# A change to a kernel

A Trainium2 kernel in Tile. Each change is traced through the code before it is run; then its result is given, and at the end why.

## The inputs

From the reference program:

~~~python
D_MODEL = 1024
BATCH = 1
SEQ = 1024
DEPTH = 2
N_META = 16
CHUNK = 64
N_PAD = (-N_META) % CHUNK
DN_HEADS = 4
DN_HEAD_DIM = 128
DN_WIDTH = DN_HEADS * DN_HEAD_DIM
SC_GROUPS = 4
SC_WIDTH = D_MODEL - DN_WIDTH
MIX_WIDTH = DN_WIDTH + SC_WIDTH
DN_CONV = 3
SC_CONV = 3
D_FF = ((-(-8 * D_MODEL // 3) + 255) // 256) * 256
RMS_EPS = 1e-6
L2_EPS = 1e-6
IN_SIZES = (3 * DN_WIDTH, DN_WIDTH, 2 * DN_HEADS, 2 * DN_HEADS, SC_WIDTH, SC_WIDTH, SC_WIDTH)
IN_WIDTH = 4 * DN_WIDTH + 4 * DN_HEADS + 3 * SC_WIDTH
kernel_name = "hymba_gdn_shortconv_encoder"
_drawn_inputs = setup_inputs
def setup_inputs(seed: int = 0) -> dict:
    key = jax.random.key(seed)
    ks = jax.random.split(key, 16)
    f32 = jnp.float32
    x = jax.random.normal(ks[0], (BATCH, SEQ, D_MODEL), f32)
    meta_tokens = jax.random.normal(ks[1], (N_META, D_MODEL), f32)
    norm1_w = 1.0 + 0.01 * jax.random.normal(ks[2], (DEPTH, D_MODEL), f32)
    w_in = jax.random.normal(ks[3], (DEPTH, D_MODEL, IN_WIDTH), f32) * D_MODEL ** -0.5
    conv_qkv_w = jax.random.normal(ks[4], (DEPTH, DN_CONV, 3 * DN_WIDTH), f32) * DN_CONV ** -0.5
    a_log = jnp.log(jax.random.uniform(ks[5], (DEPTH, 2, DN_HEADS), f32, minval=1.0, maxval=16.0))
    dt = jnp.exp(jax.random.uniform(ks[6], (DEPTH, 2, DN_HEADS), f32,
                                    minval=math.log(1e-3), maxval=math.log(1e-1)))
    dt_bias = dt + jnp.log(-jnp.expm1(-dt))
    dn_norm_w = 1.0 + 0.01 * jax.random.normal(ks[7], (DEPTH, DN_HEAD_DIM), f32)
    sc_conv_w = jax.random.normal(ks[8], (DEPTH, SC_CONV, SC_WIDTH), f32) * SC_CONV ** -0.5
    w_out = jax.random.normal(ks[9], (DEPTH, MIX_WIDTH, D_MODEL), f32) * MIX_WIDTH ** -0.5
    norm2_w = 1.0 + 0.01 * jax.random.normal(ks[10], (DEPTH, D_MODEL), f32)
    w_gate_up = jax.random.normal(ks[11], (DEPTH, D_MODEL, 2 * D_FF), f32) * D_MODEL ** -0.5
    w_down = jax.random.normal(ks[12], (DEPTH, D_FF, D_MODEL), f32) * D_FF ** -0.5
    final_norm_w = 1.0 + 0.01 * jax.random.normal(ks[13], (D_MODEL,), f32)
    return {"x": x, "meta_tokens": meta_tokens, "norm1_w": norm1_w, "w_in": w_in,
            "conv_qkv_w": conv_qkv_w, "a_log": a_log, "dt_bias": dt_bias,
            "dn_norm_w": dn_norm_w, "sc_conv_w": sc_conv_w, "w_out": w_out,
            "norm2_w": norm2_w, "w_gate_up": w_gate_up, "w_down": w_down,
            "final_norm_w": final_norm_w}
def setup_inputs(seed=0):
    import zlib
    import numpy as np
    out = dict(_drawn_inputs(seed))
    spreads = {}
    factors = {'meta_tokens': 2.865,
     'norm1_w': 3.116,
     'dn_norm_w': 8.0,
     'norm2_w': 6.153,
     'final_norm_w': 5.486}
    for name, (base, spread) in spreads.items():
        noise = np.random.default_rng([zlib.crc32(name.encode()), seed]).standard_normal(out[name].shape)
        drawn = base * np.exp(spread * noise) if base else spread * noise
        out[name] = __import__('jax').numpy.asarray(drawn.astype(out[name].dtype))
    for name, factor in factors.items():
        out[name] = (out[name] * factor).astype(out[name].dtype)
    return out
~~~

## The kernel

This version passes the check below. Parts that the changes do not touch are left out, as marked.

~~~python
from contextlib import ExitStack
import concourse.bass as bass
import concourse.tile as tile
from concourse import mybir
from concourse._compat import with_exitstack
F32 = mybir.dt.float32
F32R = mybir.dt.float32r
BF16 = mybir.dt.bfloat16
AF = mybir.ActivationFunctionType
ALU = mybir.AluOpType
DEPTH = 2
D = 1024
KT = 8
NMETA = 16
L = 1040
H = 4
HD = 128
FT = 22
# ... lines 19 to 32 left out
def trunk(ctx: ExitStack, tc: tile.TileContext, xT, w_in, w_ba, w_out, w_gu, w_dn,
          par_d, alog_d, dtb_d, cst_d, eye_d, out):
    nc = tc.nc
    sb = ctx.enter_context(tc.tile_pool(name="sb", bufs=1))
    wp = ctx.enter_context(tc.tile_pool(name="wp", bufs=3))
    dram = ctx.enter_context(tc.tile_pool(name="dram", bufs=1, space=bass.MemoryType.DRAM))
    psp = ctx.enter_context(tc.tile_pool(name="psp", bufs=2, space=bass.MemoryType.PSUM))
    cnt = [0]
    def nm(p):
        cnt[0] += 1
        return f"{p}_{cnt[0]}"
    def big(tag, dt=F32):
        return sb.tile([128, 4, L], dt, tag=tag, name=nm(tag))
    def row(tag, dt=F32, bufs=1):
        return sb.tile([128, L], dt, tag=tag, bufs=bufs, name=nm(tag))
    def t2k(tag):
        return sb.tile([128, 4, 128], F32, tag="ck2", bufs=5, name=nm(tag))
    def c4k(tag="c"):
        return sb.tile([128, L], F32, tag="c", bufs=2, name=nm(tag))
    def bank(tag):
        return psp.tile([128, 512], F32, tag=tag, bufs={"acc": 3, "a": 1, "f": 2, "b": 2}[tag], name=nm("p" + tag))
    def pa():
        return bank("a")
# ... lines 56 to 62 left out
    def after(ins, prev):
        if prev is not None:
            tc.add_manual_dep(ins.ins, prev.ins.name, dep, reason="order")
        return ins
    def at_prio(p):
        tc.cur_priority = p
    mm = nc.tensor.matmul
    act = nc.scalar.activation
    tt = nc.vector.tensor_tensor
    stt = nc.vector.scalar_tensor_tensor
    ts = nc.vector.tensor_scalar
    ptt = nc.gpsimd.tensor_tensor
    dma = nc.sync.dma_start
    adma = nc.scalar.dma_start
# ... lines 77 to 98 left out
    def wsplit(src, hi, lo, raw=None):
        kk = src.shape[1]
# ... lines 101 to 105 left out
    def wload(src, nk):
        res = []
        step = min(nk, WK)
        for k0 in range(0, nk, step):
            kk = min(step, nk - k0)
# ... lines 111 to 117 left out
    ends_ = []
    def dense(ws, xs, chunks, evac, pool=None, order=None):
        for (n0, n1) in chunks:
            n = n1 - n0
            ps = (pool or pacc)()
            K = len(xs)
# ... lines 124 to 149 left out
        return stt(out=xl, in0=h, scalar=wcol, in1=xh.bitcast(F32), op0=ALU.mult, op1=ALU.subtract)
    def add_sq(h, ss, first, add=nc.vector.tensor_tensor, dve=False, prev=None):
# ... lines 152 to 168 left out
    def finish_bc(ss, n0, n1, dst, ps=None, r=None):
        e = (n1 - n0) // 4
        sums = ps is None
        ps = bank("a") if sums else ps
# ... lines 173 to 176 left out
        nc.vector.reciprocal(out=r, in_=r)
# ... lines 178 to 182 left out
    S = [(("a0", "a1", "a2"), "a3"), (("b0", "b1", "b2"), "b3")]
    def new_x(tags):
        (t0, t1, t2), r = tags
        A, B, C = big(t0, F32R), big(t1, F32R), big(t2, F32R)
# ... lines 187 to 203 left out
        for m0, m1 in groups:
# ... lines 205 to 223 left out
        return tt(out=sqs[i], in0=hv[m], in1=hv[m], op=ALU.mult)
    def first_sums():
        order = (0, 4, 1, 5, 2, 6, 3, 7)
        for i0 in (0, 2, 4, 6):
            ready = [square(i, order[i]) for i in (i0, i0 + 1)]
            for i in (i0, i0 + 1):
                for j in range(4):
                    one = mm(fps[32 * j:32 * j + 32, 0:260], ones[:, 0:32], sqs[i][:, 260 * j:260 * j + 260], start=(i == 0), stop=(i == KT - 1), skip_group_check=True)
# ... lines 232 to 234 left out
    ident = sb.tile([128, 128], F32, name="ident")
# ... lines 236 to 245 left out
    tt(out=sel2, in0=ident[:, 0:16], in1=ident[:, 32:48], op=ALU.add)
    for j in (2, 3):
        tt(out=sel2, in0=sel2, in1=ident[:, 32 * j:32 * j + 16], op=ALU.add)
# ... lines 249 to 256 left out
    for l in range(DEPTH):
        last = l == DEPTH - 1
        X, Y = S[l % 2], S[1 - l % 2]
# ... lines 260 to 262 left out
        base = tc.cur_priority
# ... lines 264 to 278 left out
        def conv(src, dst, wc, prev=None):
            after(act(out=dst, in_=src, func=AF.Copy, scale=pcol(wc + 1)), prev)
            stt(out=dst[:, 1:L], in0=src[:, 0:L - 1], scalar=pcol(wc), in1=dst[:, 1:L], op0=ALU.mult, op1=ALU.add)
            stt(out=dst[:, 0:L - 1], in0=src[:, 1:L], scalar=pcol(wc + 2), in1=dst[:, 0:L - 1], op0=ALU.mult, op1=ALU.add)
        szd = dram.tile([4, 128, L], F32, name=nm("szd"))
        yd = dram.tile([4, 128, L], F32, name=nm("yd"))
        vkd = dram.tile([9, 128, 2, 512], F32, name=nm("vkd"))
        aqd = dram.tile([9, 2, 128, 512], F32, name=nm("aqd"))
        gd = dram.tile([72, 128], F32, name=nm("gd"))
        rnd = dram.tile([8, L], F32, name=nm("rnd"))
        od = dram.tile([9, 128, 512], F32, name=nm("od"))
        hd = dram.tile([KT, 128, L], F32, name=nm("hd"))
        m0d = dram.tile([2, 2, 4, 16, 16], F32, name=nm("m0d"))
        rsd = [dram.tile([4, 260], F32, name=nm("rsd")) for _ in range(2)]
        off = sb.tile([128, 2, 128], F32, tag="off", name=nm("off"))
        dma(off.rearrange("p a b -> p (a b)"), cst_d[:, C_NF:C_NF + 256])
        gt = big("P0")
# ... lines 296 to 303 left out
        def gate_rows():
            for (n0, n1) in FULL:
                ps = pacc()
                for k in range(KT):
                    j = k % 4
                    mm(ps[32 * j:32 * j + 32, :n1 - n0], wb[:, k, :], hrows[k][:, n0:n1], start=(k < 4), stop=(k > 3), skip_group_check=True)
                act(out=bat[:, n0:n1], in_=ps[:, :n1 - n0], func=AF.Copy)
        def gates():
            tt(out=bat, in0=bat, in1=rstd, op=ALU.mult)
            ps = bank("b")
            for c in range(9):
                s0 = 0 if c == 0 else 16 + 128 * (c - 1)
                mm(ps[:, c * 16:(c + 1) * 16], bat[:, s0:s0 + 128], sel2, start=True, stop=True)
            def small(n):
                return sb.tile([128, 2, 9, 4], F32, tag=n, name=nm(n))
            def fl(t):
                return t.rearrange("p a b c -> p (a b c)")
            g, negG, nGb, negE, gl, bkd = (small(n) for n in ("g", "negG", "nGb", "negE", "gl", "bkd"))
# ... lines 322 to 324 left out
            for d in range(2):
                tt(out=sv[0][:, 36 * d:36 * d + 36].rearrange("p (c h) -> p c h", c=9), in0=psv[:, :, 1, 4 * d:4 * d + 4],
                   in1=dtb[:, l, 4 * d:4 * d + 4].unsqueeze(1).to_broadcast([128, 9, 4]), op=ALU.add)
                ts(out=sv[0][:, 72 + 36 * d:108 + 36 * d].rearrange("p (c h) -> p c h", c=9), in0=psv[:, :, 0, 4 * d:4 * d + 4], scalar1=-1.0, scalar2=None, op0=ALU.mult)
            act(out=sv[1], in_=sv[0], func=AF.Abs)
            act(out=sv[1], in_=sv[1], func=AF.Exp, scale=-1.0)
            ts(out=sv[2], in0=sv[1], scalar1=2.0, scalar2=None, op0=ALU.add)
            nc.vector.reciprocal(out=sv[2], in_=sv[2])
            tt(out=sv[1], in0=sv[1], in1=sv[2], op=ALU.mult)
            tt(out=sv[2], in0=sv[1], in1=sv[1], op=ALU.mult)
            ts(out=sv[3], in0=sv[2], scalar1=1.0 / 17.0, scalar2=None, op0=ALU.mult)
            for q in (15, 13, 11, 9, 7, 5, 3):
                stt(out=sv[3], in0=sv[3], scalar=1.0 / q, in1=sv[2], op0=ALU.add, op1=ALU.mult)
            stt(out=sv[3], in0=sv[3], scalar=1.0, in1=sv[1], op0=ALU.add, op1=ALU.mult)
            ts(out=sv[0], in0=sv[0], scalar1=0.0, scalar2=None, op0=ALU.max)
            stt(out=sv[0], in0=sv[3], scalar=2.0, in1=sv[0], op0=ALU.mult, op1=ALU.add)
            nA = scr[:, 600:608]
            act(out=nA, in_=alog[:, l, :], func=AF.Exp)
            ts(out=nA, in0=nA, scalar1=-1.0, scalar2=None, op0=ALU.mult)
            for d in range(2):
                tt(out=g[:, d], in0=sv[0][:, 36 * d:36 * d + 36].rearrange("p (c h) -> p c h", c=9),
                   in1=nA[:, 4 * d:4 * d + 4].unsqueeze(1).to_broadcast([128, 9, 4]), op=ALU.mult)
                ts(out=g[:, d, 0, :], in0=g[:, d, 0, :], scalar1=mask16, scalar2=None, op0=ALU.mult)
            psG = bank("b")
            for d in range(2):
                mm(psG[:, 36 * d:36 * d + 36], (utri, ltri)[d], fl(g)[:, 36 * d:36 * d + 36], start=True, stop=True)
            mm(psG[:, 72:144], ones, fl(g), start=True, stop=True)
            ts(out=fl(negG), in0=psG[:, 0:72], scalar1=-1.0, scalar2=None, op0=ALU.mult)
            psT = bank("b")
            nc.tensor.transpose(psT[0:72, 0:128], fl(negG), ident)
            grows = gt[0:72, 2, 0:128]
            nc.vector.tensor_copy(grows, psT[0:72, 0:128])
            dma(gd, grows)
            tt(out=fl(nGb), in0=fl(negG), in1=sv[0][:, 72:144], op=ALU.subtract)
            act(out=fl(negE), in_=psG[:, 0:72], func=AF.Exp)
            ts(out=fl(negE), in0=fl(negE), scalar1=-1.0, scalar2=None, op0=ALU.mult)
# ... lines 361 to 366 stand in the diff
        def normalise(dst, l2, r):
            r4 = row(Y[1] + "f")[:, 0:260]
            act(out=r4, in_=l2[:, 0:260], func=AF.Sqrt, scale=1.0, bias=epsc)
            nc.vector.reciprocal(out=r4, in_=r4)
            for h in range(H):
                qdma(rnd[r + h].rearrange("(a c) -> a c", a=4), r4.rearrange("(a b) c -> a b c", b=32)[:, h, :])
            for h in range(H):
                bc = c4k("bc")
                qdma(bc, rnd[r + h].partition_broadcast(128))
                tt(out=dst[:, h, :], in0=dst[:, h, :], in1=bc, op=ALU.mult)
        def k_out(c, prev):
            n = 16 if c == 0 else 128
# ... lines 379 to 394 stand in the diff
        metas = []
        def chunk_g(c):
            if not Pd:
                Pd.extend(sb.tile([128, 4 * L], F32, tag=f"P{d}", name=nm("P")) for d in range(2))
                Pv.extend(p[:, 0:4096].rearrange("p (q i) -> p q i", i=128) for p in Pd)
                p_ = sb.tile([128, 4 * L], F32, tag=Y[0][2], name=nm("ptm"))
                ptm.extend(p_[:, 512 * i:512 * i + 512].rearrange("p (h i) -> p h i", h=4) for i in range(8))
            n, s0 = span(c)
            for d in (dirs0 if c == 0 else (0, 1)):
                gr = ptm[(2 * c + d) % 8]
                adma(gr[0:n, :, 0:n], gd[36 * d + 4 * c:36 * d + 4 * c + 4, 0:n].partition_broadcast(n))
# ... lines 406 to 430 stand in the diff
                            r0, r1, a0, a1 = (0, s, s, 16) if d == 0 else (s + 1, 16, 0, s + 1)
                            sh = [4, r1 - r0, a1 - a0]
# ... lines 433 to 452 stand in the diff
            tile_ = big(Y[0][2]).rearrange("p a b -> p (a b)")
            inv["W"], inv["X"] = tile_[:, 0:2048], tile_[:, 2048:4096]
            W, Xi = (inv[n].rearrange("p (d a b) -> p d a b", d=2, a=32) for n in "WX")
            dg = [c4k("x")[:, 0:1024].rearrange("p (a b) -> p a b", a=32) for _ in range(2)]
            for d in range(2):
                dma(Xi[:, d], eye_d)
                for b in range(4):
                    act(out=dg[d][B[b]], in_=Pv[d][B[b], :, B[b]], func=AF.Copy)
                nc.vector.transpose(out=W[:, d] if d == 0 else W[:, d].rearrange("p r c -> p c r"), in_=dg[d].rearrange("p q i -> p i q"))
        def substitute():
            W, Xi = (inv[n].rearrange("p (d a b) -> p d a b", d=2, a=32) for n in "WX")
            Tm = c4k("Tm")
            for j in range(0, 31):
# ... lines 466 to 468 left out
                tt(out=Xi[:, :, j + 1:32, 0:j + 1], in0=Xi[:, :, j + 1:32, 0:j + 1], in1=t, op=ALU.subtract)
        def invert():
# ... lines 471 to 473 left out
            for d in range(2):
                rows, cols = (Xi[:, d], Xi[:, d].rearrange("p i c -> p c i"))[::1 - 2 * d]
                nc.vector.transpose(out=XB[d].rearrange("p q c -> p c q"), in_=cols)
                nc.vector.transpose(out=ZB[:, d].rearrange("p q i -> p i q"), in_=rows)
                for b in range(4):
                    act(out=Pv[d][B[b], :, B[b]], in_=ZB[B[b], d], func=AF.Copy)
# ... lines 480 to 483 left out
            for d, f, s in (pairs[0], pairs[2]):
                fo, so = 32 * (f % 2), 32 * (s % 2)
                nc.vector.tensor_copy(XF[B[f], :, fo:fo + 32], XB[d][B[f]])
                nc.vector.tensor_copy(XF[B[s], :, so:so + 32], XB[d][B[s]])
                nc.vector.memset(XF[B[f], :, so:so + 32], 0.0)
            halves = [slice(0, 16), slice(16, 32)]
            H64 = [slice(0, 64), slice(64, 128)]
            kw = dict(start=True, stop=True, skip_group_check=True)
            def view(t, c):
                return t.rearrange("p (q c) -> p q c", c=c)
            def first():
                pss = [view(bank("f"), 32) for _ in halves]
                def turn(q):
                    out = []
                    for i in range(2):
                        out += [mm(pss[i][B[s ^ 2 * i], q, :], Pv[d][B[f], 16 * i + q, B[s]], XB[d][B[f], 16 * i + q, :], **kw) for (d, f, s) in pairs]
                    return out
                low(lambda: [turn(q) for q in range(16)][0][0], True)
                act(out=QS[:, halves[0], :], in_=pss[0], func=AF.Copy, scale=-1.0)
                act(out=QS[H64[0], halves[1], :], in_=pss[1][H64[1]], func=AF.Copy, scale=-1.0)
                act(out=QS[H64[1], halves[1], :], in_=pss[1][H64[0]], func=AF.Copy, scale=-1.0)
            def second_third(qs):
                ps2, ps3 = (view(bank(t), 32) for t in "bf")
                def turn(q):
                    out = [mm(ps2[B[f], q - qs.start, :], QS[B[s], q, :], Pv[d][B[s], q, B[s]], **kw) for (d, f, s) in pairs]
                    return out + [mm(ps3[B[s], q - qs.start, :], Pv[d][B[s], q, B[s]], QS[B[s], q, :], **kw) for (d, f, s) in (pairs[0], pairs[2])]
                low(lambda: [turn(q) for q in range(qs.start, qs.stop)][0][0], True)
                for d, f, s in (pairs[0], pairs[2]):
                    fo = 32 * (f % 2)
                    nc.vector.tensor_copy(XF[B[s], qs, fo:fo + 32], ps3[B[s]])
                for i, (d, f, s) in enumerate(pairs):
                    if i % 2:
                        act(out=Pv[d][B[f], qs, B[s]], in_=ps2[B[f]], func=AF.Copy)
                    else:
                        nc.vector.tensor_copy(Pv[d][B[f], qs, B[s]], ps2[B[f]])
            eights = [slice(8 * i, 8 * i + 8) for i in range(4)]
            def fourth():
                pss = [view(bank("fb"[i % 2]), 64) for i in range(4)]
                def turns(i):
                    out = []
                    for q in range(8):
                        for j in (i, i + 1):
                            for d in range(2):
                                F_, S_ = H64[d], H64[1 - d]
                                out.append(mm(pss[j][S_ if j == i else F_, q, :], Pv[d][F_, 8 * j + q, S_], XF[F_, 8 * j + q, :], **kw))
                    return out
                low(lambda: [turns(i) for i in (0, 2)][0][0], True)
                for j in range(4):
                    if j % 2 == 0:
                        act(out=XS[:, eights[j], :], in_=pss[j], func=AF.Copy, scale=-1.0)
                    else:
                        act(out=XS[H64[0], eights[j], :], in_=pss[j][H64[1]], func=AF.Copy, scale=-1.0)
                        ts(out=XS[H64[1], eights[j], :], in0=pss[j][H64[0]], scalar1=-1.0, scalar2=None, op0=ALU.mult)
            def fifth():
                pss = [view(bank("fb"[i % 2]), 64) for i in range(4)]
                def turns(i):
                    out = []
                    for q in range(8):
                        for j in (i, i + 1):
                            for d in range(2):
                                F_, S_ = H64[d], H64[1 - d]
                                out.append(mm(pss[j][F_ if j == i else S_, q, :], XS[S_, 8 * j + q, :], Pv[d][S_, 8 * j + q, S_], **kw))
                    return out
                low(lambda: [turns(i) for i in (0, 2)][0][0], True)
                for j in range(4):
                    for d in range(2):
                        F_, S_ = H64[d], H64[1 - d]
                        to, ps = Pv[d][F_, eights[j], S_], pss[j][F_ if j % 2 == 0 else S_]
                        if d == 0:
                            act(out=to, in_=ps, func=AF.Copy)
                        else:
                            nc.vector.tensor_copy(to, ps)
            return [first, None, lambda: second_third(halves[0]), lambda: second_third(halves[1]), None, fourth, None, fifth]
        l2s = {}
        def sums(which, q, sq_):
            if which not in l2s:
                l2s[which] = bank("f")
            for j, (n0, n1) in enumerate([(260 * j, 260 * j + 260) for j in range(4)]):
                one = mm(l2s[which][32 * j:32 * j + 32, :n1 - n0], sel[:, 3 - q:35 - q], sq_[:, n0:n1], start=(q == 0), stop=(q == 3), skip_group_check=True)
                if j == 0:
                    after(one, last_mm[0])
            if q == 3 and which == "k":
                normalise(KTt, l2s["k"], 4)
            elif q == 3:
                query_lengths(l2s["q"])
        def query_lengths(l2):
            r4 = t2k("r4").rearrange("p a b -> p (a b)")[:, 0:260]
# ... lines 571 to 585 stand in the diff
            act(out=buf, in_=row_, func=AF.Square)
            jobs.append(lambda: sums(which, q, buf))
        seq = (4, 5, 6, 7, 0, 1, 2, 3)
        opened = []
        gate_weights()
        if l > 0:
            gate_rows()
        if l == 0:
            opened = [trow(), trow()]
            ws = [pre.pop(4), pre.pop(5)]
            for n0n1 in FULL:
                for t, w, pool in zip(opened, ws, (None, lambda: bank("f"))):
                    dense(w, x, [n0n1], to_row_late(t), pool)
                    if n0n1[1] == L and pool is None:
                        first_sums()
                        gate_rows()
        for pos, i in enumerate(seq):
            hh = pos % 4
            if pos == 2:
                evp[0] = base - 60000
# ... lines 606 to 614 left out
            dst = (QT if i < 4 else KTt)[:, hh, :]
            if l == 0 and pos == 0:
                pre[seq[2]] = wload(w_in[l, seq[2]], KT)
            conv(t, dst, P_CV + 3 * i, whi_done[0] if l == 0 and pos == 0 else None)
            if i >= 4:
                lengths("k", hh, dst, t)
            if pos == 2:
                g, negG, nGb, negE, gl, bkd = gates()
# ... lines 623 to 628 left out
        for hh in range(4):
            lengths("q", hh, QT[:, hh, :], c4k("sq"))
# ... lines 631 to 635 left out
        mmp[0] = base + 1000000
        def z_tile(m):
            t = trow()
            inproj(12 + m, to_row(t), chunks=ochunks)
            t = t[:, o0:L]
            act(out=t, in_=t, func=AF.Silu)
            ts(out=t, in0=t, scalar1=pcol(P_DN), scalar2=None, op0=ALU.mult)
            dma(szd[m][:, o0:L], t)
        def low(f, hold=False):
            here = tc.cur_priority
            at_prio(mmp[0])
            one = f()
            if hold:
                after(one, last_mm[0])
            mmp[0] = tc.cur_priority
            at_prio(here)
# ... lines 652 to 665 stand in the diff
                    low(lambda: nc.tensor.transpose(ps[:, c * 128:(c + 1) * 128], vt[:, 128 * c:128 * c + 128], ident))
                act(out=vt, in_=ps, func=AF.Copy)
                adma(vkd[c0:c0 + 4, :, 0, i * 128:(i + 1) * 128].rearrange("c p e -> p c e"), vt.rearrange("p (c e) -> p c e", c=4))
        ca = [0, 1, 8, 2, 7, 3, 6, 4, 5]
        for i in range(4):
            t = trow()
            inproj(8 + i, to_row(t))
            v = trow() if i % 2 == 0 else row(Y[1] + "f")
            conv(t, v, P_CV + 3 * (8 + i))
            act(out=v, in_=v, func=AF.Silu)
            jobs.extend([lambda i=i, v=v, c0=c0: v_store(i, v, c0) for c0 in (0, 1, 5)])
        def sc_tile(i):
# ... lines 678 to 697 left out
        for j, q in enumerate((4, 5, 0, 6, 7, 1, 2, 3)):
# ... lines 699 to 710 left out
        top = tc.cur_priority
        rec = sb.tile([128, 4 * L], F32, tag=Y[0][2], name=nm("rec"))
        O = QT
        St = [t2k("S") for _ in range(2)]
        qso = [t2k("qs") for _ in range(2)]
        vvs = [c4k("vv") for _ in range(2)]
        bk = [[bank("f"), bank("f")], [bank("b"), bank("b")]]
        fin = row(Y[1] + "f")
        nfin = [0]
        done = set()
        read = {}
        def v4(t, p=128):
# ... lines 723 to 742 stand in the diff
                opened[0] = ph
            def gm(*args, **kw):
                one = mm(*args, **kw)
                if opened[0] is not None and tied:
                    after(one, ready[1 - d].get(opened[0]) if tied == 1 else ends[1 - d])
                if opened[0] == "A":
                    after(one, behind)
                opened[0] = None
                ends[d] = one
                return one
            vv = vvs[d]
            vn, vs = v4(vv[:, 0:512]), v4(vv[:, 512:1024])
            if first:
                r = V
            else:
                ks = b0
                group("A")
                for h in range(H):
                    gm(ks[0:n, h, :], KTt[:, h, s0:s0 + n], St[d][:, h, :], start=True, stop=True)
# ... lines 762 to 770 stand in the diff
                for h in range(H):
                    act(out=qs[0:n, h, :], in_=b1[0:n, h, :], func=AF.Copy, scale=negE[0:n, d, c, h:h + 1])
            yield
            vr = b1
            group("B")
            for h in range(H):
                gm(vr[0:n, h, :], Zs[h], r[0:n, h, :], start=True, stop=True)
# ... lines 778 to 832 stand in the diff
                act(out=pt[0:n, h, :], in_=o[:, h, :], func=AF.Square, accum_out=st[0:n, h:h + 1])
            stt(out=st[0:n], in0=st[0:n], scalar=1.0 / HD, in1=g[0:n, 0, c, :], op0=ALU.mult, op1=ALU.add)
            act(out=st[0:n], in_=st[0:n], func=AF.Sqrt)
            nc.vector.reciprocal(out=st[0:n], in_=st[0:n])
            tt(out=o, in0=o, in1=st[0:n].unsqueeze(2).to_broadcast([n, 4, 128]), op=ALU.mult)
            for h in range(H):
                nc.tensor.transpose(pt[:, h, 0:n], o[:, h, :], ident[0:n, 0:n])
            tt(out=O[:, :, s0:s0 + n], in0=pt[:, :, 0:n], in1=sz, op=ALU.mult)
# ... lines 841 to 847 stand in the diff
                    at_prio(prios[i])
                    try:
                        next(one)
                    except StopIteration:
                        steps[i] = None
                    prios[i] = tc.cur_priority
                if None in steps:
                    steps = []
        at_prio(top + 300000)
        mmp[0] = base + 2000000
        chunks = ochunks
        hb = [big(X[0][0]), big(X[0][1])]
# ... lines 860 to 863 left out
        for i in range(4):
# ... lines 865 to 867 left out
            yt.append(t)
            ys.append((yh[:, i, :], row(X[1], F32R, 3) if i < 3 else row(X[1] + "f", F32R)))
        for j, (n0, n1) in enumerate(chunks):
            for t, (hi, lo) in zip(yt, ys):
                after(act(out=hi[:, n0:n1], in_=t[:, n0:n1], func=AF.Copy), read.get((1, 2)) if j and not last else None)
                tt(out=lo[:, n0:n1], in0=t[:, n0:n1], in1=hi[:, n0:n1].bitcast(F32), op=ALU.subtract)
        def add_h(m, then=None):
            def f(ps, n0, n1):
                tt(out=hr[m][:, n0:n1], in0=ps, in1=hr[m][:, n0:n1], op=ALU.add)
                if then is not None:
# ... lines 878 to 888 left out
        oh, ol = (sb.tile([128, 4, L], F32R, tag=f"P{d}", name=nm("o")) for d in range(2))
# ... lines 890 to 893 left out
        for (n0, n1) in hcut[0] + hcut[1]:
            for h in range(H):
                act(out=oh[:, h, n0:n1], in_=O[:, h, n0:n1], func=AF.Copy)
                tt(out=ol[:, h, n0:n1], in0=O[:, h, n0:n1], in1=oh[:, h, n0:n1].bitcast(F32), op=ALU.subtract)
        os_ = [(oh[:, h, :], ol[:, h, :]) for h in range(H)]
        def half(ap, z):
            v = ap.rearrange("p (g e) -> p g e", g=4) if len(ap.shape) == 2 else ap.rearrange("p k (g e) -> p k g e", g=4)
            s = slice(1, 3) if z == 0 else slice(0, 4, 3)
            return v[:, s, :] if len(ap.shape) == 2 else v[:, :, s, :]
        at_prio(base + 3000000)
        evp[0], wpr[0] = base + 2100000, base + 2200000
        ss = row("rstd")
        def out_part(z, m):
            dense(wload(w_out[l, m, :, 0:4, :], 4), os_, hcut[z], add_h(m), pwide)
            v, sv = half(hr[m][:, o0:L], z), half(ss[:, o0:L], z)
            if m == 0:
                act(out=sv, in_=v, func=AF.Square)
            else:
                sq = c4k("sq")[:, 0:NB].rearrange("p (g e) -> p g e", g=2)
                act(out=sq, in_=v, func=AF.Square)
# ... lines 914 to 919 left out
        def t_split(T, src, z, k0):
            hi, lo = (t[:, k0:k0 + 2, :].rearrange("p k (g e) -> p k g e", g=2) for t in T)
            s = half(src[:, k0:k0 + 2, o0:L], z)
            act(out=hi, in_=s, func=AF.Copy)
            tt(out=lo, in0=s, in1=hi.bitcast(F32), op=ALU.subtract)
# ... lines 925 to 929 left out
        def t_sum(k, z, src, col, other, op=ALU.subtract):
            stt(out=hx(k, z), in0=src, scalar=col, in1=other, op0=ALU.mult, op1=op)
        ad = dram.tile([FT, 128, L], F32, name=nm("ad"))
        ring = [None]
        wn = [0]
        def wslot(early=False):
            i = 0 if early else wn[0] % 7
            wn[0] += not early
            if i in (0, 2, 4):
                return tuple(wp.tile([128, WK, 128], F32R, tag=t, name=nm(t)) for t in ("whi", "wlo"))
# ... lines 940 to 943 left out
        def w_op(src, early=False):
# ... lines 945 to 954 left out
        CW = E if E * 4 > 1024 else NB
        NJ = NB // CW
        def prod(ps, w, t, j, first, stop=True, prev=None):
            nk = w[0].shape[1]
            for k in range(nk):
                cs = slice(CW * j, CW * j + CW)
                th, tl = (t[0][k], t[1][k]) if isinstance(t[0], list) else (t[0][:, k, :], t[1][:, k, :])
                one = mm(ps[:, :CW], w[0][:, k, :], th[:, cs], start=first and k == 0, stop=False, skip_group_check=True)
# ... lines 963 to 965 left out
                one = mm(ps[:, :CW], w[1][:, k, :], th[:, cs], start=False, stop=stop and k == nk - 1, skip_group_check=True)
# ... lines 967 to 984 left out
        def early_weights(i):
            f, q = EARLY[i]
            A = raw4("raw")
# ... lines 988 to 998 left out
        ts(out=npar, in0=par[:, l * P_L + P_N2:l * P_L + P_N2 + 4], scalar1=-1.0, scalar2=None, op0=ALU.mult)
# ... lines 1000 to 1057 left out
        at, read_out = [0], {}
        def behind(ins):
# ... lines 1060 to 1081 left out
        def s_sum(which, n):
            S = s_raw(n)
# ... lines 1084 to 1087 left out
        def s_under(f):
            adds = []
            for i, n in enumerate({18: range(0, 4), 19: range(4, 8), 20: (8, 9), 21: (10, 11)}.get(f, ())):
                S = s_raw(n)
# ... lines 1092 to 1135 left out
        def b_load(fh, z, i):
            to = b_room()
# ... lines 1138 to 1193 left out
        TB, us, rows, gate = {}, [], [], []
# ... lines 1195 to 1235 left out
        for f in range(FT):
# ... lines 1237 to 1269 left out
            end = f == FT - 1
# ... lines 1271 to 1298 left out
            def block():
                P = [pbank(), ps["c", 1] if NJ == 2 else pbank(), ps["c", 0]]
# ... lines 1301 to 1399 left out
        def last_weights(m):
            if not fin_w:
                fin_w.append(flat(Y[0][2], F32R)[:, 0:4096].rearrange("p (m k e) -> p m k e", m=8, k=4))
                rows = [row(Y[1], F32R, 3) for _ in range(3)] + [row(Y[1] + "f", F32R)]
# ... lines 1404 to 1415 left out
        for u, (p, b, m) in enumerate(UNITS):
# ... lines 1417 to 1432 left out
            for j in range(NJ):
                ps = bks[p == "P2", m, j]
                cs = slice(CW * j, CW * j + CW)
                for k in range(3):
                    th, tl = t_slot(3 * (u // 4) + k)
                    st = p in ("P2", "P5", "P1") and b == 0 and k == 0
                    en = b == NBK - 1 and k == 2
                    one = mm(ps[:, :CW], wh[:, k, :], th[:, cs], start=st, stop=False, skip_group_check=True)
# ... lines 1441 to 1516 left out
        for base in (2576, 3088, 2064):
# ... lines 1518 to 1550 left out
def kernel(**inputs):
# ... lines 1552 to 1557 left out
    for name in _NAMES:
        arrays[f"in_{name}"] = lay[name]
        args.append(nc.dram_tensor(f"in_{name}", lay[name].shape, mybir.dt.from_np(lay[name].dtype), kind="ExternalInput").ap())
    args.append(nc.dram_tensor("out_0", (8, 128, 1024), F32, kind="ExternalOutput").ap())
# ... lines 1562 to 1566 left out
~~~

## The check

Each version is built for the chip and then run in the instruction-level simulator with its race detector on. The run must end, and the outputs must be finite and agree with the reference within bounds. A version can fail by a data race, a semaphore race, a deadlock, NaN or inf, wrong values, a read of memory that it has not written, or a refusal by the build. The simulator fills memory that was never written with NaN and refuses most reads of bytes that still belong to an earlier tile. Tile gives a tile its slot at its first write; tiles of one tag take their slots in the order in which the code first writes them, while other ready work may be reordered; a deadlock over slots is found when the kernel is built.

## Change 1, to the kernel above

~~~diff
--- before.py
+++ after.py
@@ -361,6 +361,9 @@
             tt(out=fl(bkd), in0=psG[:, 72:144], in1=fl(nGb), op=ALU.add)
             act(out=fl(bkd), in_=fl(bkd), func=AF.Exp)
             act(out=fl(gl), in_=psG[:, 72:144], func=AF.Exp)
+            m0_col(0, bkd[:, 0, 0, :])
+            if not last:
+                m0_col(1, negE[:, 1, 0, :])
             return g, negG, nGb, negE, gl, bkd
         kq = {"q": big(Y[0][1]), "k": big(Y[0][0])}
         QT, KTt = kq["q"], kq["k"]
@@ -379,16 +382,27 @@
             s0 = 0 if c == 0 else 16 + 128 * (c - 1)
             ps = pa()
             for h in range(H):
-                after(nc.tensor.transpose(ps[0:n, h * 128:(h + 1) * 128], KTt[:, h, s0:s0 + n], ident), prev if h == 0 else None)
+                after(nc.tensor.transpose(ps[:, h * 128:(h + 1) * 128], KTt[:, h, s0:s0 + 128], ident), prev if h == 0 else None)
+            n = max(n, 32)
             kt = t2k("kt")
             act(out=kt[0:n].rearrange("p a b -> p (a b)"), in_=ps[0:n], func=AF.Copy)
             adma(vkd[c, 0:n, 1, :], kt[0:n].rearrange("p a b -> p (a b)"))
-        at0 = [sb.tile([16, 4, 16], F32, tag=f"at0{d}", name=nm("at0")) for d in range(2)]
-        P0 = [sb.tile([16, 4, 16], F32, tag=f"P0{d}", name=nm("P0")) for d in range(2)]
+        at0 = [sb.tile([128, 32], F32, tag=f"at0{d}", name=nm("at0")) for d in range(2)]
+        Z0 = [sb.tile([128, 32], F32, tag=f"Z0{d}", name=nm("Z0")) for d in range(2)]
+        m0 = sb.tile([128, 3], F32, tag="m0", name=nm("m0"))
+        nc.vector.memset(m0, 1.0)
+        for d in range(2):
+            nc.vector.memset(at0[d], 0.0)
+            nc.vector.memset(Z0[d], 0.0)
+        def pack(to, src):
+            for h in range(H):
+                dma(to[32 * h:32 * h + 16, :], src[h])
+        def m0_col(i, src):
+            for h in range(H):
+                act(out=m0[32 * h:32 * h + 16, i:i + 1], in_=src[0:16, h:h + 1], func=AF.Copy)
         dirs0 = [0] if last else [0, 1]
         dtd = dram.tile([9, 2, 128, 512], F32, name=nm("dtd"))
         Pd, Pv = [], []
-        Z0 = P0
         def span(c):
             return (16, 0) if c == 0 else (128, 16 + 128 * (c - 1))
         ptm = []
@@ -406,25 +420,27 @@
                 for h in range(H):
                     stt(out=gr[0:n, h, 0:n], in0=gr[0:n, h, 0:n], scalar=nGb[0:n, d, c, h:h + 1], in1=off[0:n, d, 0:n], op0=ALU.subtract, op1=ALU.add)
                 act(out=gr[0:n, :, 0:n], in_=gr[0:n, :, 0:n], func=AF.Exp, scale=-1.0)
-                adma(dtd[c, d].rearrange("p (h i) -> p h i", h=4)[0:n, :, 0:n], gr[0:n, :, 0:n])
+                if c > 0 or not last:
+                    adma(dtd[c, d].rearrange("p (h i) -> p h i", h=4)[0:n, :, 0:n], gr[0:n, :, 0:n])
         def chunk_p(c):
             n, s0 = span(c)
             kk = bank("b").rearrange("p (h i) -> p h i", h=4)
             for h in range(H):
-                end = mm(kk[0:n, h, 0:n], KTt[:, h, s0:s0 + n], KTt[:, h, s0:s0 + n], start=True, stop=True)
+                end = mm(kk[:, h, 0:n], KTt[:, h, s0:s0 + 128], KTt[:, h, s0:s0 + n], start=True, stop=True)
                 if h == 0:
                     after(end, last_mm[0])
             k_out(c, end)
             for d in (dirs0 if c == 0 else (0, 1)):
                 gr = ptm[(2 * c + d) % 8]
-                dst = P0[d] if c == 0 else Pv[d][:, 4 * c - 4:4 * c, :]
+                P0 = t2k("p0")[0:16, :, 0:16] if c == 0 else None
+                dst = P0 if c == 0 else Pv[d][:, 4 * c - 4:4 * c, :]
                 tt(out=dst, in0=kk[0:n, :, 0:n], in1=gr[0:n, :, 0:n], op=ALU.mult)
                 if c == 0:
+                    dma(m0d[d, 0].rearrange("h j i -> j h i"), P0)
                     def meta(d=d):
                         mt = t2k("mt").rearrange("p a b -> p (a b)")[0:4].rearrange("p (w a b) -> p w a b", w=2, a=16)
                         Wm, Zm = mt[:, 0], mt[:, 1]
                         Tm = t2k("mt").rearrange("p a b -> p (a b)")[0:4, 0:256].rearrange("p (a b) -> p a b", a=16)
-                        dma(m0d[d, 0].rearrange("h j i -> j h i"), P0[d])
                         dma(Wm, m0d[d, 0])
                         dma(Zm, eye_d[0:4, :, :][:, 0:16, 0:16])
                         for s in (range(15, 0, -1) if d == 0 else range(0, 15)):
@@ -433,20 +449,29 @@
                             ptt(out=Tm[:, r0:r1, a0:a1], in0=Wm[:, r0:r1, s:s + 1].to_broadcast(sh), in1=Zm[:, s:s + 1, a0:a1].to_broadcast(sh), op=ALU.mult)
                             ptt(out=Zm[:, r0:r1, a0:a1], in0=Zm[:, r0:r1, a0:a1], in1=Tm[:, r0:r1, a0:a1], op=ALU.subtract)
                         dma(m0d[d, 1], Zm)
-                        dma(P0[d], m0d[d, 1].rearrange("h j i -> j h i"))
+                        pack(Z0[d][:, 0:16], m0d[d, 1])
                     metas.append(meta)
             if c in (0, 5) and metas:
                 metas.pop(0)()
+        def chunk_a0():
+            qk = bank("b")
+            low(lambda: [mm(qk[32 * h:32 * h + 32, 0:16], KTt[:, h, 0:32], QT[:, h, 0:16], start=True, stop=True, skip_group_check=True) for h in range(H)])
+            for d in range(2):
+                dt_ = t2k("dt")[:, 0, 0:16]
+                nc.vector.memset(dt_, 0.0)
+                pack(dt_, dtd[0, d].rearrange("p (h i) -> h p i", h=4)[:, 0:16, 0:16])
+                tt(out=at0[d][:, 0:16], in0=qk[:, 0:16], in1=dt_, op=ALU.mult)
         def chunk_a(c):
+            if c == 0:
+                return None if last else chunk_a0()
             n, s0 = span(c)
             qk = bank("b").rearrange("p (h i) -> p h i", h=4)
             low(lambda: [mm(qk[0:n, h, 0:n], KTt[:, h, s0:s0 + n], QT[:, h, s0:s0 + n], start=True, stop=True) for h in range(H)])
-            for d in (dirs0 if c == 0 else (0, 1)):
+            for d in (0, 1):
                 dt_ = t2k("dt")
                 adma(dt_[0:n, :, 0:n], dtd[c, d].rearrange("p (h i) -> p h i", h=4)[0:n, :, 0:n])
-                tt(out=at0[d] if c == 0 else dt_, in0=qk[0:n, :, 0:n], in1=dt_[0:n, :, 0:n], op=ALU.mult)
-                if c > 0:
-                    dma(aqd[c, d], dt_.rearrange("p a b -> p (a b)"))
+                tt(out=dt_, in0=qk[0:n, :, 0:n], in1=dt_[0:n, :, 0:n], op=ALU.mult)
+                dma(aqd[c, d], dt_.rearrange("p a b -> p (a b)"))
         B = [slice(32 * b, 32 * b + 32) for b in range(4)]
         inv = {}
         def sub_start():
@@ -571,15 +596,17 @@
             nc.vector.tensor_copy(r4, l2[:, 0:260])
             for h in range(H):
                 qdma(rnd[h].rearrange("(a c) -> a c", a=4), r4.rearrange("(a b) c -> a b c", b=32)[:, h, :])
-            rows = t2k("rows").rearrange("p a b -> p (a b)")[0:36, 0:128]
+            rows = t2k("rows").rearrange("p a b -> p (a b)")[:, 0:128]
             nc.gpsimd.memset(rows, 0.0)
             for h in range(H):
                 qdma(rows[9 * h:9 * h + 1, 0:16], rnd[h:h + 1, 0:16])
                 qdma(rows[9 * h + 1:9 * h + 9, :], rnd[h, 16:L].rearrange("(c p) -> c p", p=128))
             def turn():
                 ps = pa()
-                low(lambda: nc.tensor.transpose(ps[:, 0:36], rows, ident[0:36, 0:36]))
+                low(lambda: nc.tensor.transpose(ps[:, 0:128], rows, ident))
                 ts(out=g[:, 0].rearrange("p c h -> p h c"), in0=ps[:, 0:36].rearrange("p (h c) -> p h c", h=4), scalar1=HD * EPS, scalar2=HD * EPS * EPS, op0=ALU.mult, op1=ALU.add)
+                if not last:
+                    m0_col(2, g[:, 0, 0, :])
             jobs.append(turn)
         def lengths(which, q, row_, buf):
             act(out=row_, in_=row_, func=AF.Silu)
@@ -652,14 +679,14 @@
         def v_store(i, v, c0):
             ps = pa()
             if c0 == 0:
-                low(lambda: nc.tensor.transpose(ps[0:16, 0:128], v[:, 0:16], ident))
-                vm = t2k("vm")[0:16, 0, :]
+                low(lambda: nc.tensor.transpose(ps[:, 0:128], v[:, 0:128], ident))
+                vm = t2k("vm")[0:32, 0, :]
                 here = tc.cur_priority
                 at_prio(evp[0])
-                nc.vector.tensor_copy(vm, ps[0:16, 0:128])
+                nc.vector.tensor_copy(vm, ps[0:32, 0:128])
                 evp[0] = tc.cur_priority
                 at_prio(here)
-                dma(vkd[0, 0:16, 0, i * 128:(i + 1) * 128], vm)
+                dma(vkd[0, 0:32, 0, i * 128:(i + 1) * 128], vm)
             else:
                 vt = v[:, 16 + 128 * (c0 - 1):16 + 128 * (c0 + 3)]
                 for c in range(4):
@@ -723,20 +750,15 @@
             return t[0:p].rearrange("p (h e) -> p h e", h=4)
         ready, ends = [{}, {}], [None, None]
         def scan_step(d, c, first, final, tied=False, behind=None):
-            n = 16 if c == 0 else 128
-            s0 = 0 if c == 0 else 16 + 128 * (c - 1)
+            n, s0 = 128, 16 + 128 * (c - 1)
             base = d * 2048
             V, K, A, sz = (rec[:, base + 512 * i:base + 512 * i + 512].rearrange("p (h e) -> p h e", h=4) for i in range(4))
             dma(V[0:n].rearrange("p h e -> p (h e)"), vkd[c, 0:n, 0, :])
             if not final:
                 dma(K[0:n].rearrange("p h e -> p (h e)"), vkd[c, 0:n, 1, :])
-            if c > 0:
-                dma(A.rearrange("p h e -> p (h e)"), aqd[c, d])
-                Zs = [Pv[d][:, (c - 1) * 4 + h, :] for h in range(4)]
-                As = [A[:, h, :] for h in range(4)]
-            else:
-                Zs = [Z0[d][:, h, :] for h in range(4)]
-                As = [at0[d][:, h, :] for h in range(4)]
+            dma(A.rearrange("p h e -> p (h e)"), aqd[c, d])
+            Zs = [Pv[d][:, (c - 1) * 4 + h, :] for h in range(4)]
+            As = [A[:, h, :] for h in range(4)]
             b0, b1 = (v4(t) for t in bk[d])
             opened = [None]
             def group(ph):
@@ -762,9 +784,8 @@
                 r = vn
                 for h in range(H):
                     ready[d]["B"] = stt(out=r[0:n, h, :], in0=ks[0:n, h, :], scalar=negE[0:n, d, c, h:h + 1], in1=V[0:n, h, :], op0=ALU.mult, op1=ALU.add)
-            need_o = not (c == 0 and d == 0)
             qs = None
-            if need_o and not first:
+            if not first:
                 qs = qso[d]
                 for h in range(H):
                     gm(b1[0:n, h, :], QT[:, h, s0:s0 + n], St[d][:, h, :], start=True, stop=True)
@@ -778,55 +799,97 @@
             for h in range(H):
                 if not final:
                     ready[d]["C"] = act(out=vs[0:n, h, :], in_=vr[0:n, h, :], func=AF.Copy, scale=bkd[0:n, d, c, h:h + 1])
-            if need_o:
-                ready[d]["C"] = read[d, c] = act(out=vn[0:n], in_=vr[0:n], func=AF.Copy)
+            ready[d]["C"] = read[d, c] = act(out=vn[0:n], in_=vr[0:n], func=AF.Copy)
             yield
             group("C")
             if not final:
                 su = b0
                 for h in range(H):
                     gm(su[:, h, :], K[0:n, h, :], vs[0:n, h, :], start=True, stop=True)
-            extra = None
-            if c == 0 and d == 1:
-                vr2 = b0
-                for h in range(H):
-                    gm(vr2[0:n, h, :], Z0[0][:, h, :], V[0:n, h, :], start=True, stop=True)
-                extra = v4(vv[:, 512:1024])
-                act(out=extra[0:n], in_=vr2[0:n], func=AF.Copy)
-            if need_o:
-                po = b1
-                for h in range(H):
-                    gm(po[0:n, h, :], As[h], vn[0:n, h, :], start=True, stop=extra is None, skip_group_check=True)
-                    if extra is not None:
-                        gm(po[0:n, h, :], at0[0][:, h, :], extra[0:n, h, :], start=False, stop=True, skip_group_check=True)
+            po = b1
+            for h in range(H):
+                gm(po[0:n, h, :], As[h], vn[0:n, h, :], start=True, stop=True, skip_group_check=True)
             if not final:
                 for h in range(H):
                     if first:
                         ready[d]["A"] = nc.vector.tensor_copy(St[d][:, h, :], su[:, h, :])
                     else:
                         ready[d]["A"] = stt(out=St[d][:, h, :], in0=St[d][:, h, :], scalar=gl[:, d, c, h:h + 1], in1=su[:, h, :], op0=ALU.mult, op1=ALU.add)
-            if need_o:
-                pof = po[0:n].rearrange("p h e -> p (h e)")
-                if c > 0 and c not in done:
-                    done.add(c)
-                    if first:
-                        act(out=vs.rearrange("p h e -> p (h e)"), in_=pof, func=AF.Copy)
-                    else:
-                        tt(out=vs, in0=po, in1=qs, op=ALU.subtract)
-                    dma(od[c], vs.rearrange("p h e -> p (h e)"))
+            pof = po.rearrange("p h e -> p (h e)")
+            if c not in done:
+                done.add(c)
+                if first:
+                    act(out=vs.rearrange("p h e -> p (h e)"), in_=pof, func=AF.Copy)
                 else:
-                    finalize(c, n, s0, pof, qs, sz[:, :, 0:n])
+                    tt(out=vs, in0=po, in1=qs, op=ALU.subtract)
+                dma(od[c], vs.rearrange("p h e -> p (h e)"))
+            else:
+                finalize(c, n, s0, pof, qs, sz)
+        def meta_step(d, tied=False, behind=None):
+            base = d * 2048
+            V, K = (rec[:, base + 512 * i:base + 512 * i + 128] for i in range(2))
+            dma(V, vkd[0, 0:32, 0, :].rearrange("t (h e) -> h t e", h=4))
+            b0, b1 = bk[d]
+            su = v4(b0)
+            vv = vvs[d]
+            vn, vs, qs = vv[:, 0:128], vv[:, 512:640], qso[d].rearrange("p h e -> p (h e)")[:, 0:128]
+            P = [slice(32 * h, 32 * h + 32) for h in range(H)]
+            J = [slice(32 * h, 32 * h + 16) for h in range(H)]
+            def heads(ps, lhs, rhs, ph=None, start=True, stop=True):
+                for h in range(H):
+                    one = mm(ps[P[h], 0:128], lhs(h), rhs(h), start=start, stop=stop, skip_group_check=True)
+                    if h == 0 and ph and tied:
+                        after(one, ready[1 - d].get(ph) if tied == 1 else ends[1 - d])
+                    if h == 0 and ph == "A":
+                        after(one, behind)
+                ends[d] = one
+            if d == 0:
+                dma(K, vkd[0, 0:32, 1, :].rearrange("t (h e) -> h t e", h=4))
+                yield
+                heads(b1, lambda h: Z0[0][J[h], :], lambda h: V[J[h], :], "B")
+                ready[d]["C"] = act(out=vs, in_=b1[:, 0:128], func=AF.Copy, scale=m0[:, 0:1])
+                yield
+                for h in range(H):
+                    one = mm(su[:, h, :], K[J[h], :], vs[J[h], :], start=True, stop=True)
+                    if h == 0 and tied:
+                        after(one, ready[1].get("C") if tied == 1 else ends[1])
+                ends[d] = one
+                ready[d]["A"] = nc.vector.tensor_copy(St[d], su)
+                return
+            heads(b0, lambda h: KTt[:, h, 0:32], lambda h: St[d][:, h, :], "A")
+            ready[d]["B"] = stt(out=vn, in0=b0[:, 0:128], scalar=m0[:, 1:2], in1=V, op0=ALU.mult, op1=ALU.add)
+            heads(b1, lambda h: QT[:, h, 0:32], lambda h: St[d][:, h, :])
+            act(out=qs, in_=b1[:, 0:128], func=AF.Copy, scale=m0[:, 1:2])
+            yield
+            heads(b1, lambda h: Z0[1][J[h], :], lambda h: vn[J[h], :], "B")
+            heads(b0, lambda h: Z0[0][J[h], :], lambda h: V[J[h], :])
+            ready[d]["C"] = read[d, 0] = act(out=vn, in_=b1[:, 0:128], func=AF.Copy)
+            act(out=vs, in_=b0[:, 0:128], func=AF.Copy)
+            yield
+            heads(b1, lambda h: at0[1][J[h], :], lambda h: vn[J[h], :], "C", True, False)
+            heads(b1, lambda h: at0[0][J[h], :], lambda h: vs[J[h], :], None, False, True)
+            sz = rec[:, base + 1536:base + 2048].rearrange("p (h e) -> p h e", h=4)[:, :, 0:16]
+            dma(sz, szd[:, :, 0:16].rearrange("m p t -> p m t"))
+            o = fin[:, 512 * (nfin[0] % 2):512 * (nfin[0] % 2) + 128]
+            nfin[0] += 1
+            tt(out=o, in0=b1[:, 0:128], in1=qs, op=ALU.subtract)
+            pt = pa()
+            st = sb.tile([128, 4], F32, tag="st", bufs=2, name=nm("st"))[:, 0:1]
+            act(out=pt[:, 0:128], in_=o, func=AF.Square, accum_out=st)
+            stt(out=st, in0=st, scalar=1.0 / HD, in1=m0[:, 2:3], op0=ALU.mult, op1=ALU.add)
+            act(out=st, in_=st, func=AF.Sqrt)
+            nc.vector.reciprocal(out=st, in_=st)
+            ts(out=o, in0=o, scalar1=st, scalar2=None, op0=ALU.mult)
+            nc.tensor.transpose(pt[:, 0:128], o, ident)
+            tt(out=O[:, :, 0:16], in0=pt[:, 0:128].rearrange("p (h t) -> p h t", h=4)[:, :, 0:16], in1=sz, op=ALU.mult)
         def finalize(c, n, s0, pof, qs, sz):
             ob = fin[:, 512 * (nfin[0] % 2):512 * (nfin[0] % 2) + 512]
             nfin[0] += 1
             o = ob[0:n].rearrange("p (h e) -> p h e", h=4)
             dma(sz, szd[:, :, s0:s0 + n].rearrange("m p t -> p m t"))
-            if c > 0:
-                dma(ob[0:n], od[c])
-                tt(out=o, in0=o, in1=qs[0:n], op=ALU.subtract)
-                tt(out=ob[0:n], in0=pof, in1=ob[0:n], op=ALU.add)
-            else:
-                tt(out=ob[0:n], in0=pof, in1=qs[0:n].rearrange("p h e -> p (h e)"), op=ALU.subtract)
+            dma(ob[0:n], od[c])
+            tt(out=o, in0=o, in1=qs[0:n], op=ALU.subtract)
+            tt(out=ob[0:n], in0=pof, in1=ob[0:n], op=ALU.add)
             pt = v4(pa())
             st = sb.tile([128, 4], F32, tag="st", bufs=2, name=nm("st"))
             for h in range(H):
@@ -841,7 +904,10 @@
         nb = 8 if last else 9
         order = [((1, s), (0, s)) if s < nb else ((0, s),) for s in range(9)]
         for group in order:
-            steps = [scan_step(d, s if d == 0 else 8 - s, s == 0, s == (8, nb - 1)[d], len(group) > 1 and 1 + i, ends_[-3] if s == 8 else None) for i, (d, s) in enumerate(group)]
+            steps = []
+            for i, (d, s) in enumerate(group):
+                c, tied, behind = s if d == 0 else 8 - s, len(group) > 1 and 1 + i, ends_[-3] if s == 8 else None
+                steps.append(meta_step(d, tied, behind) if c == 0 else scan_step(d, c, s == 0, s == (8, nb - 1)[d], tied, behind))
             prios = [base - 17000 + 400 * s + 200 * i for i, (d, s) in enumerate(group)]
             while steps:
                 for i, one in enumerate(list(steps)):
~~~

### Trace

1. The hunks in order.
- `gates`: ScalarE copies of `bkd[:,0,0,:]` and `negE[:,1,0,:]` into columns 0 and 1 of the new `m0`.
- `k_out`: 128-column transposes into bank "a"; chunk 0 stores 32 rows in `vkd[0,:,1,:]`.
- `at0` and `Z0` become [128,32] tiles, zeroed; `m0` is [128,3], set to 1.0; `pack` and `m0_col` are new.
- `chunk_g`: the `dtd` store is skipped for chunk 0 of the last layer.
- `chunk_p`: `kk` gets 128 partitions; `P0` becomes a "ck2" tile stored to `m0d[d,0]` at once; `meta` ends in `pack`.
- `chunk_a0`: four matmuls into quadrants of a bank "b" tile, packed `dt_`, result in `at0`.
- `query_lengths`: `rows` on 128 partitions; `m0` column 2.
- `v_store`: 128-column transpose, 32 rows into `vkd[0,:,0,:]`.
- `scan_step`, `finalize`: chunk 0 branches removed. `meta_step` is new and works in `bk[d]`, `rec`, `vvs`, `qso`, `fin`, `St`.
- The group loop calls `meta_step` when c is 0.

2. Is `m0` written before `m0_col` runs? `gates()` is called at `pos == 2` of the `seq` loop, after `nc.vector.memset(m0, 1.0)` is traced. `m0_col` writes partitions 32h..32h+15 from partitions 0..15, column h. Starts 0, 32, 64, 96 match the existing `act(out=QS[H64[0], ...], in_=pss[1][H64[1]])` in kind. Rows 32h+16..32h+31 keep 1.0. Column 2 is copied after the `ts` that fills `g[:, 0]`, so it holds the epsilon term. Its rows for the 16 tokens come from `rows`, fully zeroed by the memset before the loads. No unwritten byte is read.

3. Are the widened reads written? For c=0, `KTt[:, h, 0:128]` and `v[:, 0:128]` lie in rows that `conv` fills over all 1040 columns. For c=8, s0 = 16+896 = 912 and 912+128 = 1040, the last column. `k_out` stores `kt[0:32]`, and four `v_store` calls with c0=0 fill `vkd[0,0:32,0,0:512]`. `meta_step` loads rows 0:32 as `h t e`, so partition 32h+t holds token t of head h. Both loads are covered.

4. `chunk_p(0)`. `kk[:, h, 0:16]` has 128 output partitions from a 128-column stationary operand, and the `tt` reads `kk[0:16,:,0:16]` only. `P0` is written and then read by one DMA, so its "ck2" slot frees without waiting on later work. `meta` reads `m0d[d,0]`, which that DMA wrote. `pack(Z0[d][:,0:16], m0d[d,1])` puts head h on partitions 32h..32h+15, row j, column i, the layout the old `"h j i -> j h i"` gave per head. Columns 16:32 stay zero.

5. `chunk_a0`. Each matmul contracts over 128 partitions and writes `qk[32h:32h+32, 0:16]`, a column tile. The Trainium skill, "PSUM — Partial Sum Buffer", allows different column tiles in one bank, and each start flag clears bits only in its own quadrant. All 128 partitions of `qk[:,0:16]` are written. `dt_` is zeroed, then rows 32h..32h+15 come from `dtd[0,d]`, stored for both d when `not last`. The last layer returns `None` and never reads `at0` or `dtd[0]`, because nb = 8 gives c = 8..1 for d=1. The product is zero in the padding rows.

6. Which steps reach `meta_step`? With s=0, the group is ((1,0),(0,0)): d=1 has c=8 and runs `scan_step`; d=0 has c=0 and runs `meta_step(0, tied=2)`. With s=8 and not last, d=1 has c=0. So `meta_step(0)` runs first in both layers.

7. Phase B of `meta_step(0)`: `heads(b1, Z0[0][J[h], :], V[J[h], :], "B")`. Operands start at partition 32h with 16 rows, output is `b1[32h:32h+32, 0:128]`.
- h=0: row tile 0, quadrant 0. h=1: row tile 32, quadrant 1. h=3: row tile 96, quadrant 3.
- These are different row tiles in one bank, but each in its own quadrant, so no bank × quadrant pair is shared. This is the likely safe form; the measured collision concerns one bank × quadrant.
- Output rows 16..31 of each quadrant are zero from the zero columns of `Z0`. `vs` is then finite on all 128 partitions.

8. Phase C of `meta_step(0)`: `mm(su[:, h, :], K[J[h], :], vs[J[h], :], start=True, stop=True)` with `su = v4(b0)`.
- h=0: operands on partitions 0..15, row tile 0. The stationary operand has 128 columns, so the output is partitions 0..127, columns 0..127 of `b0`.
- h=1: partitions 32..47, row tile 32, output partitions 0..127, columns 128..255 of the same `b0`.
- h=2: row tile 64, columns 256..383. h=3: row tile 96, columns 384..511.
- `b0` is `bk[0][0]`, one [128,512] fp32 tile, which is 2 KiB per partition, one bank. All four matmuls write all four quadrants of it.

9. Does anything keep these four apart? The only edge is `after(one, ... ends[1])` on h=0, which places the first behind the other direction's last matmul. Nothing stands between h and h+1. Tile orders accesses to one bank between two engines, while two TensorE writes get queue order only. The Trainium skill, "TensorE: Matmul & The Clock Gate", says matmuls start and end in program order, but those in distinct row groups run concurrently, a few nanoseconds apart. The Trainium skill, "PSUM — Partial Sum Buffer", says that different row tiles must not access one bank at once, and that such writes, of one tiling mode, into one bank × quadrant raise a collision. The columns are disjoint, and no data dependency adds a wait between two TensorE writes. The removed code used `K[0:n, h, :]`, always from partition 0, one row tile. The change therefore brings four unsynchronised row tiles into one bank × quadrant: a PSUM bank conflict, at the first scan group of layer 0.

10. `meta_step(1)`, briefly. Phase A writes column tiles from 128-row operands. The last two `heads` calls accumulate per quadrant: start on the first, no start on the second, same row tile per quadrant, with no clearing matmul in between. `o`, `st` and `pt[:, 0:128]` are written on all 128 partitions; padding rows give sqrt of 1.0 plus a finite sum. `ready[0].get` may return `None`, which `after` accepts. `read[1, 0]` is kept.

11. `scan_step` after the edit. Every c is above 0, so `aqd[c,d]` and `Pv` are written. In the last layer d=1 visits c=8..1 and d=0 visits c=1..8, so each chunk is stored once and finalised once. `nc.vector.tensor_copy(St[d], su)` writes all of `St[0]` before its first read. The removed blocks carried no explicit waits. The matmul builder's own checks are not printed and are not relied on.

12. Weighing. Written-before-read checks close, and SBUF growth is a few hundred bytes per partition. The conflict of steps 8 and 9 is in the program on every schedule and is reached at s=0 of layer 0. The diagonal placement of step 7 is a lesser possibility of the same kind and comes slightly earlier. The forecast is a PSUM bank conflict between TensorE row tiles writing `b0`.

Verdict before the run: it fails with a data race (chance of passing: 10 in 100).

### Result

The version failed with a data race.

~~~text
PsumBankConflict: PSUM bank conflict (core 0): PE WRITE(pf_451_4213) and the earlier PE WRITE(pf_451_4213) both use PSUM bank 6, partitions 0-31, and nothing orders them: the earlier instruction is PE instruction #2051 and engine PE is only synchronized with PE instructions through #2035. PSUM collision: two Tensor Engine matmuls from different row tiles (stationary operands at SBUF partitions 0 and 32, tiling mode 32x128) write the same PSUM bank quadrant (partitions 0-127 and 0-127) without ordering. The PE array runs different row tiles of one tiling mode concurrently; on trn2 this is NRT error 1004 (PSUM_COLLISION) at 4 or more fp32 columns per matmul and silently wrong sums at 1-2 columns.
Prior Instruction I-4251 :  PE Matmult wait:S[DMAHW5_49]>=384 out=[dt.float32@pf_451_4213_set:[[512, 128], [1, 128]]] in=[dt.float32@vv_449_4211_set+512:[[1040, 16], [1, 128]], dt.float32@rec_444_4206_set+512:[[4160, 16], [1, 128]]] start_tensor_calc=True stop_tensor_calc=True tile_size=(32, 128) tile_position=(0, 0) 
Current Instruction I-4252 :  PE Matmult out=[dt.float32@pf_451_4213_set+128:[[512, 128], [1, 128]]] in=[dt.float32@vv_449_4211_set+33792:[[1040, 16], [1, 128]], dt.float32@rec_444_4206_set+133632:[[4160, 16], [1, 128]]] start_tensor_calc=True stop_tensor_calc=True tile_size=(32, 128) tile_position=(32, 0) 
~~~

## Trying a fix

Steps 8 and 9 found it: prior I-4251 is h=0 at tile_position (0, 0), current I-4252 is h=1 at (32, 0), both writing bank 6. Full-height operands, with `vs` block-diagonal by head, put all four `su` matmuls in one row tile.

~~~diff
--- before.py
+++ after.py
@@ -848,8 +848,11 @@
                 yield
                 heads(b1, lambda h: Z0[0][J[h], :], lambda h: V[J[h], :], "B")
-                ready[d]["C"] = act(out=vs, in_=b1[:, 0:128], func=AF.Copy, scale=m0[:, 0:1])
+                vsb = v4(vv[:, 512:1024])
+                nc.vector.memset(vsb, 0.0)
+                for h in range(H):
+                    ready[d]["C"] = act(out=vsb[P[h], h, :], in_=b1[P[h], 0:128], func=AF.Copy, scale=m0[P[h], 0:1])
                 yield
                 for h in range(H):
-                    one = mm(su[:, h, :], K[J[h], :], vs[J[h], :], start=True, stop=True)
+                    one = mm(su[:, h, :], K, vsb[:, h, :], start=True, stop=True)
                     if h == 0 and tied:
                         after(one, ready[1].get("C") if tied == 1 else ends[1])
~~~

All four matmuls now contract over 128 partitions, so no two row tiles meet in `b0`. Foreign heads meet zeros; padding rows of `K` are loaded and finite, those of `vsb` are zero. The block fits columns 512 to 1023 of `vv`, with no new tile. The diagonal `heads` calls were reached earlier without complaint. The remaining risk is a fault in `meta_step(1)` or the scheduling that this stop hid. Chance of passing: 77 in 100.

The patched version passed the check.

The run confirms the cure; the patched version was not run on a chip. The patch adds a memset and three more copies. "The diagonal `heads` calls were reached earlier" held only for phase B of `meta_step(0)`.

## Why change 1 failed

The rule, which the message states: matmuls from different row tiles of one tiling mode must not write one bank × quadrant unsynchronised. Before the change chunk 0 went through `scan_step`, whose `gm(su[:, h, :], K[0:n, h, :], ...)` always takes its operands from partition 0, so one row tile wrote the bank and queue order was enough.

At 128 fp32 columns per matmul a chip would raise the collision error, by the message; not run on a chip.

The trace in hindsight. The forecast was right. Steps 8 and 9 decided it. The line that step 9 calls removed code stays in `scan_step`; only chunk 0 no longer reaches it. Step 12 was false on one point that did not bear on the verdict: SBUF does not grow by a few hundred bytes per partition. Two `at0` and two `P0` tiles of [16,4,16] fp32 took 4 × 256 = 1024 bytes per partition, while two `at0` and two `Z0` tiles of [128,32] take 4 × 128 = 512, and `m0` adds 12, all before padding.

The doubt of step 7 is settled for the checker only: the patched version keeps `heads(b1, lambda h: Z0[0][J[h], :], ...)` and passes. Step 9 also cites a rule against different row tiles in one bank at once, whatever the quadrants, so that form stays open on a chip; not run.

Step 5 rested on the left-out place where `chunk_a` is called, and step 2 on the builder accepting shifted partitions. The build accepted the copies of step 2, since a run followed. The failing run stopped at the conflict, so only the patched version's pass, which covers both layers, bears out step 5 in the check.

To carry over. When a change packs heads into 32-partition quadrants and slices matmul operands at partitions 32h, list for each matmul its row tile and the bank × quadrants it writes. Matmuls from different row tiles of one tiling mode that write a common bank × quadrant, with nothing ordering them, can collide even on disjoint columns.
